# A change to a kernel

A Trainium2 kernel in raw Bass. Each change is traced through the code before it is run; then its result is given, and at the end why.

## The inputs

From the reference program:

~~~python
D_MODEL = 2048
BATCH = 1
SEQ = 256
DEPTH = 1
DEC_BATCH = 8
DEC_SEQ = 1
PAST_LEN = 256
PAGE_SIZE = 128
MIX_WIDTH = D_MODEL
ATT_WIDTH = MIX_WIDTH // 2
CONV_WIDTH = MIX_WIDTH - ATT_WIDTH
V_DIM = 128
N_ATT_HEADS = ATT_WIDTH // V_DIM
QK_HALF = V_DIM // 2
QK_DIM = 2 * QK_HALF
CONV_K = 3
N_GROUPS = 4
EXPERTS_PER_GROUP = 8
N_EXPERTS = N_GROUPS * EXPERTS_PER_GROUP
TOP_K = 2
D_EXPERT = D_MODEL // 4
MOE_BLOCK = 128
Q_BLOCK = 128
EPS = 1e-6
IN_COLS = 3 * ATT_WIDTH + 3 * CONV_WIDTH
kernel_name = "hybrid_diffattn_shortconv_hiermoe_step"
_drawn_inputs = setup_inputs
def setup_inputs(seed: int = 0) -> dict:
    key = jax.random.key(seed)
    ks = jax.random.split(key, 26)
    f32 = jnp.float32
    def nrm(k, shape, scale):
        return jax.random.normal(k, shape, f32) * scale
    n_pages = PAST_LEN // PAGE_SIZE
    n_used = DEC_BATCH * n_pages
    n_pool = n_used + max(1, n_used // 4)
    page_table = jax.random.permutation(ks[5], n_pool)[:n_used].reshape(DEC_BATCH, n_pages).astype(jnp.int32)
    return {
        "x_prompt": nrm(ks[0], (BATCH, SEQ, D_MODEL), 1.0),
        "x_sample": nrm(ks[1], (DEC_BATCH, DEC_SEQ, D_MODEL), 1.0),
        "cache_k": nrm(ks[2], (DEPTH, n_pool, PAGE_SIZE, N_ATT_HEADS, QK_DIM), 1.0),
        "cache_v": nrm(ks[3], (DEPTH, n_pool, PAGE_SIZE, N_ATT_HEADS, V_DIM), 1.0),
        "state_conv": nrm(ks[4], (DEPTH, DEC_BATCH, CONV_K - 1, CONV_WIDTH), 1.0),
        "page_table": page_table,
        "norm_mix": 1.0 + nrm(ks[6], (DEPTH, D_MODEL), 0.02),
        "w_in": nrm(ks[7], (DEPTH, D_MODEL, IN_COLS), D_MODEL ** -0.5),
        "g_q": 1.0 + nrm(ks[8], (DEPTH, QK_HALF), 0.02),
        "g_k": 1.0 + nrm(ks[9], (DEPTH, QK_HALF), 0.02),
        "lam_q1": nrm(ks[10], (DEPTH, QK_HALF), 0.1),
        "lam_k1": nrm(ks[11], (DEPTH, QK_HALF), 0.1),
        "lam_q2": nrm(ks[12], (DEPTH, QK_HALF), 0.1),
        "lam_k2": nrm(ks[13], (DEPTH, QK_HALF), 0.1),
        "g_sub": 1.0 + nrm(ks[14], (DEPTH, V_DIM), 0.02),
        "conv_w": nrm(ks[15], (DEPTH, CONV_K, CONV_WIDTH), CONV_K ** -0.5),
        "w_out": nrm(ks[16], (DEPTH, MIX_WIDTH, D_MODEL), MIX_WIDTH ** -0.5),
        "norm_ffn": 1.0 + nrm(ks[17], (DEPTH, D_MODEL), 0.02),
        "w_router_group": nrm(ks[18], (DEPTH, D_MODEL, N_GROUPS), D_MODEL ** -0.5),
        "b_router_group": nrm(ks[19], (DEPTH, N_GROUPS), 0.01),
        "w_router_expert": nrm(ks[20], (DEPTH, D_MODEL, N_EXPERTS), D_MODEL ** -0.5),
        "b_router_expert": nrm(ks[21], (DEPTH, N_EXPERTS), 0.01),
        "w_gate": nrm(ks[22], (DEPTH, N_EXPERTS, D_MODEL, D_EXPERT), D_MODEL ** -0.5),
        "w_up": nrm(ks[23], (DEPTH, N_EXPERTS, D_MODEL, D_EXPERT), D_MODEL ** -0.5),
        "w_down": nrm(ks[24], (DEPTH, N_EXPERTS, D_EXPERT, D_MODEL), D_EXPERT ** -0.5),
    }
def setup_inputs(seed=0):
    import zlib
    import numpy as np
    out = dict(_drawn_inputs(seed))
    spreads = {}
    factors = {'g_q': 3.228,
     'lam_q1': 5.193,
     'g_sub': 8.403,
     'b_router_group': 4.504,
     'b_router_expert': 26.83,
     'norm_ffn': 4.018}
    for name, (base, spread) in spreads.items():
        noise = np.random.default_rng([zlib.crc32(name.encode()), seed]).standard_normal(out[name].shape)
        drawn = base * np.exp(spread * noise) if base else spread * noise
        out[name] = __import__('jax').numpy.asarray(drawn.astype(out[name].dtype))
    for name, factor in factors.items():
        out[name] = (out[name] * factor).astype(out[name].dtype)
    return out
~~~

## The kernel

This version passes the check below. Parts that the changes do not touch are left out, as marked.

~~~python
from contextlib import ExitStack
import concourse.bass as bass
from concourse import mybir
F32 = mybir.dt.float32
I32 = mybir.dt.int32
ALU = mybir.AluOpType
ACT = mybir.ActivationFunctionType
AX = mybir.AxisListType
P = 128
D = 2048
KT = D // P
SEQ = 256
NB = 8
T = SEQ + NB
TT = 3
# ... lines 16 to 19 left out
CONV = D - ATT
# ... lines 21 to 27 left out
F = D // 4
# ... lines 29 to 32 left out
SLOTS = 8
UNIT = 4096
UC = UNIT // KT
TPU = UC // P
EG = 4
C = P // EG
NG = NE // EG
PASS_SLOTS = NE * C
MAXPASS = -(-T // C)
# ... lines 42 to 52 left out
COLUMN = {"q": 0, "k": ATT, "v": 2 * ATT, "B": 3 * ATT, "C": 3 * ATT + CONV, "X": 3 * ATT + 2 * CONV}
# ... lines 54 to 57 left out
PAGES_AT = [3, 3, 3, 3, 2, 2, 0, 0]
PAGES_BY = [sum(PAGES_AT[:i]) for i in range(CT + 1)]
NPAGES = NB * NPG
NIN = BCX + 3 * CT
# ... lines 62 to 68 stand in the diff
    CONST_AT[_name] = (_n, _n + _w)
    _n += _w
NCONST = _n
NFIRST = CONST_AT["fold"][0]
# ... lines 73 to 89 left out
MIX_BANKS = {s: (6, 7) for s in STEPS}
MIX_BANKS.update({(0, 0, EG - 1): (0, 1), (1, 0, EG - 1): (2, 5), (2, None, EG - 1): (4,), (1, 1, EG - 1): (3, 6)})
Y_ORDER = ([(0, g) for g in range(4)] + [(1, g) for g in range(2)] + [None]
           + [(1, g) for g in range(2, 4)] + [(2, g) for g in range(4)])
# ... lines 94 to 100 stand in the diff
    def add(self, ins):
        ins.then_inc(self.sem, 1)
        self.n += 1
    def wait(self):
        self.eng.wait_ge(self.sem, self.base + self.n)
    def do(self, ins):
        self.add(ins)
        self.wait()
def build(nc, ins, outs):
    ctx = ExitStack()
    with ctx:
        def sb(name, shape, dt=F32):
            return ctx.enter_context(nc.sbuf_tensor(name, shape, dt))
        def sem(name):
            return ctx.enter_context(nc.semaphore(name))
        ring = sb("ring", [P, SLOTS, UNIT])
        xa = sb("xa", [P, TT, D])
        bc = sb("bc", [P, 2 * KT * T])
        cat = sb("cat", [P, KT, T])
# ... lines 120 to 126 left out
        bank = [ctx.enter_context(nc.psum_tensor(f"bank{i}", [P, 512], F32)) for i in range(8)]
        def const(name):
            a, b = CONST_AT[name]
            return consts[:, a:b]
# ... lines 131 to 134 left out
        ident = const("ident")
        hT = bc[:, 0:KT * T].rearrange("p (k t) -> p k t", t=T)
        qkT = bc[:, KT * T:].rearrange("p (k t) -> p k t", t=T)
        vrow = xa[:, 0, :].rearrange("p (t c) -> p t c", t=2)
        qrows = xa[0:NB, 0, 0:ATT]
        tmp = xa[:, 1:3, :].rearrange("p a n -> p (a n)")
# ... lines 141 to 155 left out
        pvrows = xa[:, 0, 0:ATT]
        vT = [cat[:, 14 + i, :] for i in range(2)]
        kvstage = [cat[:, 11:14, :].rearrange("p k t -> p (k t)")[:, 384 * i:384 * i + 384] for i in range(2)]
# ... lines 159 to 169 left out
        ssum = piece(4)
        srstd = piece(4)
# ... lines 172 to 180 left out
        gffn = gains[:, :]
        rawrows = ring[:, SLOTS - 1, 0:256]
        lamraw = ring[:, SLOTS - 1, 256:256 + 4 * HALF]
        lamprod = ring[:, SLOTS - 1, 512:512 + HALF]
# ... lines 185 to 191 stand in the diff
        y0 = KT * T
        sqy = [bc[:, y0 + T * i:y0 + T * i + T] for i in range(2)]
        sacc = bc[:, y0 + 2 * T:y0 + 3 * T]
        h2s = bc[0:NB, y0:y0 + D]
# ... lines 196 to 208 left out
        second = [late("tri"), late("pad")[:, 0:P], const("blk")]
        catf = cat[:, :, :].rearrange("p k t -> p (k t)")
        h2 = catf[:, 0:2 * D].rearrange("p (t d) -> p t d", t=2)
        actT = catf[:, 2 * D:2 * D + P].rearrange("p (c s) -> p c s", c=FC)
# ... lines 213 to 221 left out
        gs, w_n, ew = (rt(TT) for _ in range(3))
        gex = rt(TT * GROUPS)
        lem, oh1, oh2, mask = (rt(TT * NE) for _ in range(4))
        before_ = rt(TT * NE)
        gtop, etop, eat = (rt(TT * 8) for _ in range(3))
        gidx, eidx = (rt(TT * 8).bitcast(mybir.dt.uint32) for _ in range(2))
        both4 = flat(4 * NE)
        both = both4[:, 0:TT * NE].rearrange("p (t e) -> p t e", t=TT)
# ... lines 230 to 234 left out
        cwork = flat(MAXPASS)
# ... lines 236 to 238 left out
        slot_full = [sem(f"slot_full{i}") for i in range(SLOTS)]
        x_in = [sem(f"x_in{i}") for i in range(TT)]
# ... lines 241 to 244 left out
        w0_half = sem("w0_half")
        zeroed = sem("zeroed")
        late_in = sem("late_in")
        wr_in = sem("wr_in")
# ... lines 249 to 255 stand in the diff
        sums1 = sem("sums1")
        spread_ready = sem("spread_ready")
        factors = sem("factors")
# ... lines 259 to 264 stand in the diff
        h_T = sem("h_T")
        h_ready = sem("h_ready")
        tile_done = sem("tile_done")
        squared = sem("squared")
# ... lines 269 to 372 left out
        def _(sp):
# ... lines 374 to 376 left out
            for t in range(2):
                sp.dma_start(xa[:, t, :], xp[t]).then_inc(x_in[t], 16)
            for n, (kind, u) in enumerate(FRONT):
                s = slot_of(n)
                if n == 0:
# ... lines 382 to 385 left out
                    sp.dma_start(consts[:, NFIRST:], ins["consts"][:, NFIRST:]).then_inc(consts2_in, 16)
                    continue
                if n == SLOTS - 3:
                    sp.dma_start(pages[:, :], ins["page_table"].rearrange("(o b) g -> o (b g)", o=1)).then_inc(pages_in, 16)
                    sp.wait_ge(h_ready, KT)
                    sp.wait_ge(act_step, 1)
                if n >= SLOTS:
                    used_wait(sp, n - SLOTS)
                if kind == "W":
                    sp.dma_start(ring[:, s, :].rearrange("p (k c) -> p k c", k=KT),
                                 w_out[:, :, u * UC:(u + 1) * UC]).then_inc(slot_full[s], 16)
                elif kind == "QB":
                    sp.wait_ge(q_stored, 16)
                    sp.dma_start(ring[:, s, :].rearrange("p (b c) -> p b c", b=4),
                                 qrows_dram[4 * u:4 * u + 4, :].partition_broadcast(P)).then_inc(slot_full[s], 16)
                elif kind in ("KP", "VP"):
                    if (kind, u) == ("KP", 0):
                        sp.wait_ge(pages_in, 16)
                    pool_rows = ins["cache_k" if kind == "KP" else "cache_v"].rearrange("l n s h c -> (l n) s (h c)")
                    for i in range(PPU):
                        j = u * PPU + i
                        page = sp.value_load(pages[0:1, j:j + 1], min_val=0, max_val=pool_rows.shape[0] - 1)
                        sp.dma_start(ring[:, s, i * ATT:(i + 1) * ATT],
                                     pool_rows[bass.ds(page, 1), :, :].rearrange("o s c -> s (o c)")
                                     ).then_inc(slot_full[s], 16)
                else:
                    c0 = COLUMN[kind] + u * UC
                    sp.dma_start(ring[:, s, :].rearrange("p (k c) -> p k c", k=KT),
                                 w_in[:, :, c0:c0 + UC]).then_inc(slot_full[s], 16)
            wg = ins["w_gate"].rearrange("l (g j) (p k) f -> (l g) p j (k f)", j=EG, k=KT)
            wu = ins["w_up"].rearrange("l (g j) (p k) f -> (l g) p j (k f)", j=EG, k=KT)
            wd = ins["w_down"].rearrange("l (g j) (p k) d -> (l g) p j (k d)", j=EG, k=FC)
            def stream_unit(g, j, i, s):
                half = i % 2
                src = (wg, wu, wd)[i // 2][bass.ds(g, 1), :, j, half * UNIT:(half + 1) * UNIT].rearrange("o p n -> p (o n)")
                sp.dma_start(ring[:, s, :], src).then_inc(slot_full[s], 16)
# ... lines 422 to 427 left out
            def group(g, it):
                for j in range(EG):
                    for i in range(UPE):
                        m = j * UPE + i
                        s = slot_of(NFRONT + m)
                        expert_used(m - SLOTS, it)
                        stream_unit(g, j, i, s)
            for m in range(UPG):
                s = slot_of(NFRONT + m)
                j, i = divmod(m, UPE)
                if m < SLOTS:
                    used_wait(sp, NFRONT + m - SLOTS)
                else:
                    expert_used(m - SLOTS, 0)
# ... lines 442 to 445 left out
            npass = sp.value_load(npass_sb[0:1, 0:1], min_val=1, max_val=MAXPASS)
# ... lines 447 to 457 left out
            for step in STEPS[-5:]:
                t, h, j = step
                if t == 2:
                    added(step, 0)
                    for n in range(4):
                        sp.dma_start(outs["y_sample"].rearrange("b o d -> b (o d)")[:, n * 512:(n + 1) * 512],
                                     xa[n * C:n * C + NB, 2, 0:512]).then_inc(y_stored, 16)
                    continue
                for n in (2 * h, 2 * h + 1):
                    added(step, n - 2 * h - 1)
                    cols = slice(512 * n, 512 * n + 512)
                    sp.dma_start(y[t][:, cols], xa[:, t, cols]).then_inc(y_stored, 16)
            sp.wait_ge(y_stored, 192)
            sp.wait_ge(state_stored, 16)
            sp.wait_ge(stored[0], STORED[0] + 16)
# ... lines 473 to 511 stand in the diff
                            "C": (c_copied, i + 1), "X": (u_ready, i + 1), "B": (conv_ready, i + 1),
                            "W": (y_copied, i + 1)}[kind]
                pe.wait_ge(s, value)
            def tile(n):
# ... lines 516 to 522 left out
                w = ring[:, front_at[unit][0], :].rearrange("p (k c) -> p k c", k=KT)
                order = range(KT)
                src = hT
                if kind == "W":
                    order = [*range(H, KT), *range(H)]
                    src = cat
# ... lines 529 to 540 left out
            def half_sums(t):
# ... lines 542 to 546 left out
                pe.matmul(bank[3][:, 0:T], const("blk"), sq[t % 2], start=True, stop=True).then_inc(summed, 1)
            def rows(t):
# ... lines 549 to 555 left out
                if t >= H:
                    for i in range(2):
                        pe.transpose(bank[4][:, i * P:i * P + P], src[:, i * P:i * P + P], ident)
                pe.transpose(bank[4][0:NB, 2 * P:3 * P], src[:, SEQ:T], ident).then_inc(rows_T, 1)
            def head_sums(h):
# ... lines 561 to 563 left out
                pe.matmul(bank[3][:, 0:SEQ], const("ones"), osq, start=True, stop=True).then_inc(o_summed, 1)
            def head_scores(h):
# ... lines 566 to 568 left out
                for q0, q1, b0 in ((P, SEQ, 0), (0, P, SEQ)):
# ... lines 570 to 574 left out
            def head_turn(h):
# ... lines 576 to 578 left out
                pe.transpose(bank[7][:, 0:P], diff[:, 2 * P:3 * P], ident)
                pe.transpose(bank[7][:, P:2 * P], diff[:, 0:P], ident)
                pe.transpose(bank[7][:, 2 * P:3 * P], diff[:, P:2 * P], ident).then_inc(diff_T, 1)
            def head_pv(h):
                pe.wait_ge(diffT_copied, h + 1)
                pe.wait_ge(v_rows, h + 1)
                pe.matmul(bank[7][:, 0:SEQ], vrow[:, 0, h * HD:(h + 1) * HD], diffT[:, 0:SEQ], start=True, stop=False)
                pe.matmul(bank[7][:, P:SEQ], vrow[:, 1, h * HD:(h + 1) * HD], diffT[:, SEQ:SEQ + P],
                          start=False, stop=True).then_inc(pv, 1)
            def sample_rows():
                pe.wait_ge(page_sum, NPAGES)
                pe.wait_ge(biased, H)
                for g in range(NPG):
                    pe.transpose(bank[5][:, g * PAGE:(g + 1) * PAGE],
                                 keysc[:, g, :, :, :].rearrange("p c h b -> p (c h b)"), ident)
                pe.wait_ge(self_ready, 1)
                pe.matmul(bank[6][:, 0:1], selfqk, const("ones")[:, 0:1], start=True, stop=True).then_inc(s_T, 1)
            def sample_keys():
# ... lines 597 to 600 left out
                pe.matmul(bank[6][:, 2 * H * NB:3 * H * NB], const("ones"), selfsel, start=True, stop=True).then_inc(s_pair, 1)
# ... lines 602 to 624 left out
            def sample_sums():
                pe.wait_ge(o_squared, H + 1)
                pe.matmul(bank[4][:, 0:H * NB], const("ones"), osq[:, 0:H * NB], start=True, stop=True).then_inc(o_summed, 1)
# ... lines 628 to 649 left out
            pe.transpose(bank[5][0:(2 + NB) * CT, 0:P], stash, ident).then_inc(stash_T, 1)
# ... lines 651 to 732 left out
            with pe.Fori(0, npass) as r:
                with pe.Fori(0, NG) as g:
                    it = r * NG + g
                    def weights(j, i):
# ... lines 737 to 739 left out
                        pe.wait_ge(slot_full[s], it * (16 * UPG // SLOTS) + (front_total[s] + 16 * before))
# ... lines 741 to 748 left out
                    def fold(x, src, copied, e):
                        pe.wait_ge(copied, e + 1)
                        for c in range(FC):
                            m = pe.matmul(bank[3][:, (x * FC + c) * C:(x * FC + c + 1) * C], src[:, c::FC], const("fold"),
# ... lines 753 to 774 left out
                    for j in range(EG):
# ... lines 776 to 805 left out
                        for t in range(TT):
                            for c in range(4):
                                m = pe.matmul(bank[5][c * C:(c + 1) * C, t * P:(t + 1) * P], gate[:, t, j * C:(j + 1) * C], ident,
# ... lines 809 to 826 left out
        @block.scalar
        def _(act):
            A = nc.scalar.activation
# ... lines 830 to 837 stand in the diff
                              (rawrows[:, P:2 * P], ins["state_conv"].rearrange("l b j (i p) -> (l b j i) p", p=P))):
# ... lines 839 to 864 stand in the diff
                n_vecs[0] += 1
            for i, name in enumerate(("lam_q1", "lam_k1", "lam_q2", "lam_k2")):
                vec(lamraw[:, i * HALF:(i + 1) * HALF], ins[name].partition_broadcast(P).rearrange("p l d -> p (l d)"))
            for c in range(2):
                vec(gqk[c * HALF:(c + 1) * HALF, 0:1], ins["g_q"].rearrange("l (d o) -> (l d) o", o=1))
                vec(gqk[c * HALF:(c + 1) * HALF, 1:2], ins["g_k"].rearrange("l (d o) -> (l d) o", o=1))
# ... lines 871 to 878 stand in the diff
            n_stored = [0, 0]
            def square(t):
                act.wait_ge(tile_done, t + 1)
                if t >= 2:
                    act.wait_ge(summed, t - 1)
                A(sq[t % 2], bank[t % 3][:, 0:T], ACT.Square).then_inc(squared, 1)
            def root(t):
# ... lines 886 to 888 left out
                A(rstd[t % 2], bank[3][:, 0:T], ACT.Sqrt, bias=const("eps")).then_inc(rooted, 1)
            def copy_v(h):
# ... lines 891 to 894 left out
                A(vT[t % 2], bank[t % 3][:, 0:T], ACT.Copy)
                A(vTs[:, h * NB:(h + 1) * NB], bank[t % 3][:, SEQ:T], ACT.Copy).then_inc(v_copied, 1)
            def rows_outgoing(t):
# ... lines 898 to 900 left out
                if t < H:
                    A(qrows[:, cols], bank[4][0:NB, 2 * P:3 * P], ACT.Copy).then_inc(rows_out, 1)
# ... lines 903 to 912 left out
                if t >= 2 * H:
                    A(vrow[:, :, cols], bank[4][:, 0:2 * P].rearrange("p (t c) -> p t c", t=2), ACT.Copy).then_inc(v_rows, 1)
                else:
                    A(stage[:, 0:2 * P], bank[4][:, 0:2 * P], ACT.Copy)
                A(stage[0:NB, 2 * P:3 * P], bank[4][0:NB, 2 * P:3 * P], ACT.Copy).then_inc(rows_out, 1)
# ... lines 918 to 927 left out
            def head_root(h, cols=SEQ):
# ... lines 929 to 931 left out
                A(ord_[:, 0:cols], bank[3 if h < H else 4][:, 0:cols], ACT.Sqrt, bias=const("eps"), scale=1.0 / HD).then_inc(o_rooted, 1)
            for n in range(NIN):
# ... lines 934 to 937 left out
                elif (n - BCX) % 3 == 0:
# ... lines 939 to 942 left out
                    A(ctmp, bank[n % 3][:, 0:T], ACT.Copy).then_inc(c_copied, 1)
# ... lines 944 to 950 left out
                if stage == 0 and 0 <= h < H:
                    act.wait_ge(biased, h + 1)
                    for x in range(4):
                        a, b = ((0, 256), (256, 512), (512, 640), (640, 768))[x]
                        A(prob[:, a:b], prob[:, a:b], ACT.Exp, bias=nmax[:, x:x + 1], accum_out=esum[:, x:x + 1]).then_inc(exped, 1)
                if stage == 1 and 0 <= h < H:
                    act.wait_ge(diff_T, h + 1)
                    A(diffT, bank[7][:, 0:3 * P], ACT.Copy).then_inc(diffT_copied, 1)
                if stage == 2 and 0 <= h < H:
                    act.wait_ge(pv, h + 1)
                    A(osq, bank[7][:, 0:SEQ], ACT.Square).then_inc(o_squared, 1)
                if n == SAMPLE0:
                    act.wait_ge(s_biased, 1)
                    A(rowsc, rowsc, ACT.Exp, bias=nmax[:, 0:1], accum_out=esum[:, 0:1]).then_inc(s_exped, 1)
                if n == SAMPLE0 + 3:
                    act.wait_ge(s_whole, 1)
                    A(osq[:, 0:H * NB], osamp[:, 0:H * NB], ACT.Square).then_inc(o_squared, 1)
# ... lines 968 to 975 left out
            A(outrows[0:(2 + NB) * CT, :], bank[5][0:(2 + NB) * CT, 0:P], ACT.Copy).then_inc(stash_out, 1)
# ... lines 977 to 982 left out
            for j in range(KT):
# ... lines 984 to 986 left out
                A(sqy[j % 2] if j else sacc, yT[:, j, :], ACT.Square).then_inc(y_squared, 1)
            n_turned = 0
            for at in Y_ORDER:
# ... lines 990 to 995 left out
                A(to, bank[Y_BANKS[n_turned % 4]][0:n, :].rearrange("p (q k) -> p k q", k=KT), ACT.Copy).then_inc(h2_ready, 1)
                n_turned += 1
                if n_turned == 1:
                    act.wait_ge(sums2, 1)
                    A(rms[:, 0:2], bank[3][:, P:P + 2], ACT.Sqrt, bias=const("eps"), scale=1.0 / D)
                    A(rms[0:NB, 2:3], bank[3][0:NB, P + 2:P + 3], ACT.Sqrt, bias=const("eps")[0:NB, :], scale=1.0 / D
                      ).then_inc(rms_ready, 1)
            def copy_rows(e, first=False):
# ... lines 1004 to 1006 left out
                A(xrow, bank[4][:, :], ACT.Copy).then_inc(xrow_copied, 1)
# ... lines 1008 to 1011 left out
            A(gex, gex, ACT.Exp).then_inc(gexed, 1)
            A(ew, ew, ACT.Exp).then_inc(gexed, 1)
            act.wait_ge(x2_zero, 1)
            for n in range(4):
                A(xa[n * C:n * C + NB, 2, 0:512].rearrange("p (q k) -> p q k", k=KT),
                  h2s.rearrange("p (k q) -> p q k", k=KT)[:, 32 * n:32 * n + 32, :], ACT.Copy).then_inc(xs_moved, 1)
            act.wait_ge(routed, 1)
            npass = act.value_load(npass_sb[0:1, 0:1], min_val=1, max_val=MAXPASS)
            with act.Fori(0, npass) as r:
                with act.Fori(0, NG) as g:
                    it = r * NG + g
                    for j in range(EG):
                        e = it * EG + j
                        act.wait_ge(g_done, e + 1)
                        A(g_sb, bank[0][:, :], ACT.Copy).then_inc(g_copied, 1)
# ... lines 1027 to 1029 left out
                        A(gateT, bank[5][:, 0:TT * P].rearrange("p (t s) -> p t s", t=TT), ACT.Copy).then_inc(gateT_copied, 1)
                        act.wait_ge(folded, e + 1)
                        A(actT, bank[3][:, 0:P].rearrange("p (c s) -> p c s", c=FC), ACT.Silu).then_inc(silu_done, 1)
                        act.wait_ge(down_done, e + 1)
                        A(ye, bank[2][:, :], ACT.Copy).then_inc(ye_copied, 1)
        @block.vector
# ... lines 1036 to 1071 stand in the diff
                st.do(V.tensor_tensor_reduce(lamprod, lamraw[:, 2 * i * HALF:(2 * i + 1) * HALF],
                                             lamraw[:, (2 * i + 1) * HALF:(2 * i + 2) * HALF], 1.0, 0.0,
                                             ALU.mult, ALU.add, lamv[:, i:i + 1]))
            V.tensor_scalar(gqk[:, 0:1], gqk[:, 0:1], HALF ** -0.5, None, ALU.mult).then_inc(act_step, 1)
# ... lines 1076 to 1080 left out
            st.do(V.tensor_tensor(lamv[:, 0:1], lamv[:, 2:3], const("neg_c1"), ALU.mult))
            st.do(V.tensor_tensor(lamv[:, 0:1], lamv[:, 0:1], const("c0"), ALU.add))
            def normalise(t):
                r = rstd[t % 2]
                dve.wait_ge(rooted, t + 1)
                st.do(V.reciprocal(r, r))
# ... lines 1087 to 1090 left out
            def page(j):
                b, g = divmod(j, NPG)
                dve.wait_ge(page_mul, j + 1)
                s, _ = front_at[("KP", j // PPU)]
                src = ring[:, s, (j % PPU) * ATT:(j % PPU + 1) * ATT].rearrange("p (h c d) -> p h c d", h=H, c=2)
                V.tensor_reduce(keysc[:, g, :, :, b].rearrange("p c h -> p h c"), src, AX.X, ALU.add).then_inc(page_sum, 1)
            def head_out(h):
                dve.wait_ge(o_rooted, h + 1)
                st.do(V.reciprocal(ord_, ord_))
                V.scalar_tensor_tensor(cat[:, h, 0:SEQ], bank[7][:, 0:SEQ], gsub[:, 1:2], ord_, ALU.mult, ALU.mult
                                       ).then_inc(o_ready, 1)
            def bias_scores(i):
# ... lines 1103 to 1105 left out
                for c in range(2):
                    st.add(V.scalar_tensor_tensor(prob[:, c * SEQ:(c + 1) * SEQ], const("dist"), SLOPES[i],
                                                  bank[5 + c][:, 0:SEQ], ALU.mult, ALU.add))
                for c in range(2):
                    st.add(V.scalar_tensor_tensor(prob[:, 512 + c * P:512 + (c + 1) * P], const("dist")[:, P:2 * P], SLOPES[i],
                                                  bank[5 + c][:, SEQ:SEQ + P], ALU.mult, ALU.add))
# ... lines 1112 to 1115 left out
            def difference(i):
# ... lines 1117 to 1119 left out
                st.do(V.reciprocal(rsum, esum))
# ... lines 1121 to 1127 left out
            def conv_input(i):
# ... lines 1129 to 1134 left out
                st.add(V.tensor_scalar(conv[:, 0:SEQ], upad[:, 0:SEQ], tap[0], None, ALU.mult))
                st.do(V.tensor_scalar(conv[:, SEQ:T], prev[:, :, 0, i], tap[0], None, ALU.mult))
                st.add(V.scalar_tensor_tensor(conv[:, 0:SEQ], upad[:, 1:SEQ + 1], tap[1], conv[:, 0:SEQ], ALU.mult, ALU.add))
                st.do(V.scalar_tensor_tensor(conv[:, SEQ:T], prev[:, :, 1, i], tap[1], conv[:, SEQ:T], ALU.mult, ALU.add))
                st.do(V.scalar_tensor_tensor(conv, upad[:, 2:T + 2], tap[2], conv, ALU.mult, ALU.add))
                st.add(V.tensor_copy(out[:, :, i], upad[:, SEQ:T + 2]))
            def conv_output(i):
# ... lines 1142 to 1146 left out
                V.tensor_tensor(cat[:, CT + i, :], conv, bank[n % 3][:, 0:T], ALU.mult).then_inc(conv_ready, 1)
            def self_scores():
                st.do(V.memset(selfqk, 0.0))
                for c in range(2):
                    q = slice(c * HALF, (c + 1) * HALF)
                    ins_ = V.tensor_tensor(selfqk[q, c * H * NB:(c + 1) * H * NB].rearrange("p (h b) -> p h b", h=H),
                                           qkT[q, 0:H, SEQ:T], qkT[q, H:2 * H, SEQ:T], ALU.mult)
# ... lines 1154 to 1157 left out
            def sample_max():
                dve.wait_ge(s_T, 1)
                st.add(V.scalar_tensor_tensor(rowsc[:, 0:PAST], const("kpos"), const("slope"), bank[5][:, 0:PAST], ALU.mult, ALU.add))
# ... lines 1161 to 1163 left out
                st.do(V.reciprocal(rsum[:, 0:1], esum[:, 0:1]))
                st.do(V.tensor_tensor(rsum[:, 0:1], rsum[:, 0:1], lamv[:, 0:1], ALU.mult))
                st.do(V.tensor_scalar(rowsc, rowsc, rsum[:, 0:1], None, ALU.mult))
                V.tensor_scalar(selfsel, const("sel"), rowsc[:, PAST:PAST + 1], None, ALU.mult).then_inc(s_probs, 1)
# ... lines 1168 to 1183 left out
                st.wait()
                V.tensor_tensor(osamp[:, 0:H * NB], selfsel, bank[3][:, 0:H * NB], ALU.add).then_inc(s_whole, 1)
            for n in range(NIN):
                if 1 <= n <= 2 * H:
# ... lines 1188 to 1194 stand in the diff
                if stage == 0:
                    if 0 <= h < H:
                        bias_scores(h)
                    if 1 <= h <= H:
# ... lines 1199 to 1220 left out
            st.do(V.reciprocal(ord_[:, 0:H * NB], ord_[:, 0:H * NB]))
            V.scalar_tensor_tensor(cat[:, 0:H, SEQ:T], osamp.rearrange("p (h b) -> p h b", h=H), gsub[:, 1:2],
# ... lines 1223 to 1292 left out
            V.tensor_tensor(gex, gex, srstd[:, 0:TT].unsqueeze(2).to_broadcast([P, TT, GROUPS]), ALU.mult).then_inc(gex_ready, 1)
# ... lines 1294 to 1302 left out
            def select(a, b, each):
                for t in range(TT):
                    st.add(V.tensor_scalar(second[t][:, a:b], iota[:, a:b], pos2[:, t:t + 1], None, ALU.is_equal))
                    st.do(V.tensor_scalar(sel[:, t, a:b], iota[:, a:b], pos1[:, t:t + 1], srstd[:, t:t + 1], ALU.is_equal, ALU.mult))
                    ins_ = V.scalar_tensor_tensor(sel[:, t, a:b], second[t][:, a:b], srstd[:, t:t + 1], sel[:, t, a:b],
# ... lines 1308 to 1321 left out
            st.do(V.tensor_scalar(cwork, const("kth"), cmax, None, ALU.is_lt))
# ... lines 1323 to 1331 left out
            st.do(V.reciprocal(w1.unsqueeze(2), w_n))
            st.do(V.tensor_tensor(w2.unsqueeze(2), w1.unsqueeze(2), ew, ALU.mult))
            dve.wait_ge(routed, 1)
            npass = dve.value_load(npass_sb[0:1, 0:1], min_val=1, max_val=MAXPASS)
            before = st.n
            with dve.Fori(0, npass) as r:
                with dve.Fori(0, NG) as g:
# ... lines 1339 to 1352 left out
                    def mix_adds(step):
# ... lines 1354 to 1356 left out
                        if t == 2:
                            V.tensor_tensor(xa[:, 2, 0:512], xa[:, 2, 0:512], bank[to[0]][:, :], ALU.add).then_inc(mix_added, 1)
                        else:
                            for n in (2 * h, 2 * h + 1):
                                cols = slice(n * 512, (n + 1) * 512)
                                V.tensor_tensor(xa[:, t, cols], xa[:, t, cols], bank[to[n % 2]][:, :], ALU.add).then_inc(mix_added, 1)
# ... lines 1363 to 1381 left out
                        mix_adds(step)
            assert st.n - before == LOOP_STEPS, st.n - before
        @block.gpsimd
# ... lines 1385 to 1391 stand in the diff
                b = j // NPG
                if j % PPU == 0:
                    arrived(pool, ("KP", j // PPU))
                if b % 4 == 0 and j % NPG == 0:
                    arrived(pool, ("QB", b // 4))
                s, _ = front_at[("KP", j // PPU)]
                sq_, _ = front_at[("QB", b // 4)]
                kp = ring[:, s, (j % PPU) * ATT:(j % PPU + 1) * ATT]
                G.tensor_tensor(kp, kp, ring[:, sq_, (b % 4) * ATT:(b % 4 + 1) * ATT], ALU.mult).then_inc(page_mul, 1)
# ... lines 1401 to 1408 left out
            G.memset(wrv, 0.0).then_inc(wr_zero, 1)
            G.memset(rbias, FAR).then_inc(wr_zero, 1)
            pool.wait_ge(wr_zero, 2)
            pool.dma_start(wrv[:, :, 0:GROUPS], ins["w_router_group"].rearrange("l (k p) e -> (l p) k e", p=P)).then_inc(wr_in, 16)
            pool.dma_start(wrv[:, :, RG:], ins["w_router_expert"].rearrange("l (k p) e -> (l p) k e", p=P)).then_inc(wr_in, 16)
            pool.dma_start(rbias[:, 0:GROUPS], ins["b_router_group"].partition_broadcast(P).rearrange("p l e -> p (l e)")
                           ).then_inc(wr_in, 16)
            pool.dma_start(rbias[:, RG:], ins["b_router_expert"].partition_broadcast(P).rearrange("p l e -> p (l e)")
                           ).then_inc(wr_in, 16)
            pool.wait_ge(wr_in, 64)
            G.tensor_tensor(wrv, wrv, gffnT.unsqueeze(2).to_broadcast([P, KT, RE]), ALU.mult).then_inc(wr_ready, 1)
            pool.wait_ge(o_ready, H + 1)
            G.memset(xa[:, 2, 0:512], 0.0).then_inc(x2_zero, 1)
            pool.dma_start(consts[:, late0:late0 + 512], ins["late"]).then_inc(late_in, 16)
            pool.wait_ge(xe_ready, 1)
            for t in range(2):
                for g in range(4):
                    G.tensor_copy(xa[:, t, 512 * g:512 * g + 512].rearrange("p (q k) -> p q k", k=KT),
# ... lines 1427 to 1431 left out
def _constants():
    import numpy as np
    c = np.zeros((P, NCONST), np.float32)
    def put(name, x):
        a, b = CONST_AT[name]
        c[:, a:b] = x
    r = np.arange(P)
    put("ident", np.eye(P))
    put("ones", 1.0)
    put("fold", np.tile(np.eye(C), (EG, 1)))
    put("blk", np.kron(np.eye(2), np.ones((HALF, HALF))) / HALF)
    put("sel", np.tile(np.eye(H * NB), (2, 1)))
    back = P + r[:, None] - np.arange(SEQ)[None, :]
    put("dist", np.where(back >= 0, -back, FAR))
    put("kpos", np.arange(PAST)[None, :] - PAST)
# ... lines 1447 to 1452 stand in the diff
    def put_late(name, x):
        a, b = LATE_AT[name]
        late[:, a:b] = x
    put_late("iota", r[None, :])
    put_late("tri", (r[:, None] < r[None, :]))
    put_late("group", (np.arange(NE) // EPG)[None, :])
    return {"consts": c, "late": late}
_OUTS = [("y_prompt", (1, SEQ, D)), ("y_sample", (NB, 1, D)), ("k_prompt", (1, 1, SEQ, H, HD)),
         ("v_prompt", (1, 1, SEQ, H, HD)), ("conv_prompt", (1, 1, 2, CONV)), ("k_sample", (1, NB, 1, H, HD)),
         ("v_sample", (1, NB, 1, H, HD)), ("conv_sample", (1, NB, 2, CONV))]
def kernel(**inputs):
    import numpy as np
# ... lines 1465 to 1467 left out
    arrays = {name: np.ascontiguousarray(a) for name, a in {**inputs, **_constants()}.items()}
    ins = {name: nc.dram_tensor(f"in_{name}", a.shape, mybir.dt.from_np(a.dtype), kind="ExternalInput").ap()
           for name, a in arrays.items()}
    outs = {name: nc.dram_tensor(f"out_{name}", shape, F32, kind="ExternalOutput").ap() for name, shape in _OUTS}
    build(nc, ins, outs)
    r = run_bass_kernel_spmd(nc, [{f"in_{name}": a for name, a in arrays.items()}], core_ids=[0])
    return tuple(r.results[0][f"out_{name}"] for name, _ in _OUTS)
~~~

## The check

Each version is built for the chip and then run in the instruction-level simulator with its race detector on. The run must end, and the outputs must be finite and agree with the reference within bounds. A version can fail by a data race, a semaphore race, a deadlock, NaN or inf, wrong values, a read of memory that it has not written, or a refusal by the build. The simulator fills memory that was never written with NaN and refuses most reads of bytes that still belong to an earlier tile.

## Change 1, to the kernel above

~~~diff
--- before.py
+++ after.py
@@ -62,7 +62,7 @@
 HEAD0 = 2 * H + 2
 SAMPLE0 = HEAD0 + 3 * H
 PPU = 4
-CONSTS = [("ident", P), ("ones", P), ("eps", 1), ("slope", 1), ("neg_c1", 1), ("c0", 1), ("kth", MAXPASS),
+CONSTS = [("ident", P), ("ones", P), ("eps", 1), ("slope", 1), ("neg_c1", 1), ("c0", 1), ("kth", MAXPASS), ("token", NB),
           ("fold", C), ("blk", P), ("sel", H * NB), ("dist", SEQ), ("kpos", PAST)]
 CONST_AT, _n = {}, 0
 for _name, _w in CONSTS:
@@ -94,7 +94,7 @@
 Y_BANKS = (4, 1, 2, 0)
 NY = 12
 X0_BANKS = (3, 4, 5, 6)
-X1_BANKS = (1, 2, 3, 4)
+X1_BANKS = (0, 1, 2, 3)
 class Steps:
     def __init__(self, eng, sem):
         self.eng, self.sem, self.n, self.base = eng, sem, 0, 0
@@ -185,7 +185,10 @@
         sqjunk = ring[:, SLOTS - 2, 0:D]
         spread = ring[:, SLOTS - 2, D:D + TT * P].rearrange("p (t c) -> p t c", t=TT)
         rstdB = ring[:, SLOTS - 3, D:D + T]
-        sqjunk2 = ring[:, SLOTS - 3, 0:D]
+        sqjunk2 = ring[:, SLOTS - 3, 0:P]
+        token_sums = ring[:, SLOTS - 3, P:P + NB]
+        cold = ring[:, SLOTS - 3, 2 * P:3 * P]
+        xs16 = xa[:, 2, 0:P]
         sqjunk3 = ring[:, SLOTS - 3, D + 512:D + 512 + D // 2]
         sqjunk4 = ring[:, SLOTS - 2, D + 512:D + 512 + D // 2]
         yT = hT
@@ -249,7 +252,7 @@
         wr_zero = sem("wr_zero")
         pages_in = sem("pages_in")
         x2_zero = sem("x2_zero")
-        x_clear = sem("x_clear")
+        cold_zero = sem("cold_zero")
         raw_T = sem("raw_T")
         raw_copied = sem("raw_copied")
         sums1_dve = sem("sums1_dve")
@@ -259,6 +262,9 @@
         factors_ready = sem("factors_ready")
         xT_copied = sem("xT_copied")
         xT_dve = sem("xT_dve")
+        token_ready = sem("token_ready")
+        token_summed = sem("token_summed")
+        token_rooted = sem("token_rooted")
         xT_stored = sem("xT_stored")
         xT_in = [sem("xT_in0"), sem("xT_in1")]
         sqrt1 = sem("sqrt1")
@@ -473,39 +479,36 @@
             sp.wait_ge(stored[1], STORED[1] + 16 * NB)
         @block.tensor
         def _(pe):
+            pe.wait_ge(cold_zero, 1)
+            for _ in range(10):
+                pe.matmul(bank[7][:, 0:P], cold, cold, start=True, stop=True)
             pe.wait_ge(consts_in, 16)
-            pe.wait_ge(x_in[0], 16)
-            for g in range(4):
-                for kk in range(4):
-                    k = 4 * g + kk
-                    m = pe.transpose(bank[X0_BANKS[g]][:, kk * P:(kk + 1) * P], xa[:, 0, k * P:(k + 1) * P], ident)
-                m.then_inc(h_T, 1)
-            pe.wait_ge(x_in[2], 16)
-            for k in range(KT):
-                m = pe.transpose(bank[0][:, k * NB:(k + 1) * NB], xa[0:NB, 2, k * P:(k + 1) * P], ident[0:NB, 0:NB])
-            m.then_inc(h_T, 1)
+            for t in range(2):
+                pe.wait_ge(x_in[t], 16)
+                for g in range(4):
+                    if t == 1 and g == 3:
+                        pe.wait_ge(xT_dve, 1)
+                    for kk in range(4):
+                        k = 4 * g + kk
+                        m = pe.transpose(bank[(X0_BANKS, X1_BANKS)[t][g]][:, kk * P:(kk + 1) * P], xa[:, t, k * P:(k + 1) * P], ident)
+                    m.then_inc(h_T, 1)
             pe.wait_ge(raw_in, 64)
             nr = 3 * CT + 2 * KT
             pe.transpose(bank[7][:, 0:nr], rawrows[0:nr, 0:P], ident[0:nr, 0:nr])
-            pe.transpose(bank[7][:, P:2 * P], rawrows[:, P:2 * P], ident).then_inc(raw_T, 1)
-            pe.wait_ge(x_in[1], 16)
-            for g in range(4):
-                if g >= 2:
-                    pe.wait_ge(xT_copied, g - 1)
-                for kk in range(4):
-                    k = 4 * g + kk
-                    m = pe.transpose(bank[X1_BANKS[g]][:, kk * P:(kk + 1) * P], xa[:, 1, k * P:(k + 1) * P], ident)
-                m.then_inc(h_T, 1)
+            pe.transpose(bank[7][:, P:2 * P], rawrows[:, P:2 * P], ident)
+            pe.wait_ge(x_in[2], 16)
+            pe.transpose(bank[7][:, 2 * P:3 * P], xs16, ident).then_inc(raw_T, 1)
             pe.wait_ge(spread_ready, 1)
-            pe.wait_ge(xT_dve, 1)
-            pe.matmul(bank[5][:, 0:P], const("ones"), spread[:, 0, :], start=True, stop=True)
-            pe.matmul(bank[5][:, SEQ:T], const("ones"), spread[:, 2, 0:NB], start=True, stop=True).then_inc(factors, 1)
+            pe.wait_ge(xT_dve, 2)
+            pe.matmul(bank[4][:, 0:P], const("ones"), spread[:, 0, :], start=True, stop=True)
+            pe.wait_ge(token_ready, 1)
+            pe.matmul(bank[4][:, SEQ:T], const("ones"), token_sums, start=True, stop=True).then_inc(factors, 1)
             pe.wait_ge(spread_ready, 2)
-            pe.wait_ge(xT_dve, 2)
-            pe.matmul(bank[6][:, 0:P], const("ones"), spread[:, 1, :], start=True, stop=True).then_inc(factors, 1)
+            pe.wait_ge(xT_dve, 3)
+            pe.matmul(bank[5][:, 0:P], const("ones"), spread[:, 1, :], start=True, stop=True).then_inc(factors, 1)
             def bank_free(n):
                 if n < 3:
-                    pe.wait_ge(xT_copied, 3 + n)
+                    pe.wait_ge(xT_copied, 1 + n)
                     return
                 kind, i = TILES[n - 3]
                 s, value = {"q": (qk_ready, i + 1), "k": (qk_ready, H + i + 1), "v": (v_copied, i + 1),
@@ -830,8 +833,7 @@
             act.dma_start(consts[:, 0:NFIRST], ins["consts"][:, 0:NFIRST]).then_inc(consts_in, 16)
             act.wait_ge(zeroed, 1)
             A(nmax[:, 1:2], nmax[:, 0:1], ACT.Sqrt)
-            act.wait_ge(x_clear, 1)
-            act.dma_start(xa[0:NB, 2, :], ins["x_sample"].rearrange("b o d -> b (o d)")).then_inc(x_in[2], 16)
+            act.dma_start(xs16, ins["x_sample"].rearrange("b o (k c) -> (b o k) c", c=P)).then_inc(x_in[2], 16)
             for part, src in ((rawrows[3 * CT + KT:3 * CT + 2 * KT, 0:P], ins["norm_mix"].rearrange("l (k p) -> (l k) p", p=P)),
                               (rawrows[3 * CT:3 * CT + KT, 0:P], ins["norm_ffn"].rearrange("l (k p) -> (l k) p", p=P)),
                               (rawrows[0:3 * CT, 0:P], ins["conv_w"].rearrange("l j (i p) -> (l j i) p", p=P)),
@@ -839,26 +841,29 @@
                 act.dma_start(part, src).then_inc(raw_in, 16)
             act.wait_ge(x_in[0], 16)
             A(sqjunk, xa[:, 0, :], ACT.Square, accum_out=ssum[:, 0:1]).then_inc(sums1, 1)
-            for g in range(2):
-                act.wait_ge(h_T, g + 1)
-                A(cat[:, 4 * g:4 * g + 4, 0:P], bank[X0_BANKS[g]].rearrange("p (k c) -> p k c", k=4), ACT.Copy).then_inc(xT_copied, 1)
             act.wait_ge(consts_in, 16)
             act.wait_ge(sums1, 1)
-            act.wait_ge(sums1_dve, 1)
-            A(srstd[:, 0:3:2], ssum[:, 0:3:2], ACT.Sqrt, bias=const("eps"), scale=1.0 / D).then_inc(sqrt1, 1)
+            A(srstd[:, 0:1], ssum[:, 0:1], ACT.Sqrt, bias=const("eps"), scale=1.0 / D).then_inc(sqrt1, 1)
             act.wait_ge(x_in[1], 16)
             A(sqjunk4, xa[:, 1, D // 2:], ACT.Square, accum_out=ssum[:, 3:4]).then_inc(sums1, 1)
-            act.wait_ge(h_T, 5)
-            A(cat[:, :, SEQ:T], bank[0][:, 0:KT * NB].rearrange("p (k b) -> p k b", k=KT), ACT.Copy).then_inc(xT_copied, 1)
-            act.wait_ge(sums1_dve, 3)
+            act.wait_ge(x_in[2], 16)
+            A(sqjunk2, xs16, ACT.Square, accum_out=ssum[:, 2:3]).then_inc(sums1, 1)
+            def copy_x1(g):
+                act.wait_ge(h_T, 5 + g)
+                A(cat[:, 4 * g:4 * g + 4, P:SEQ], bank[X1_BANKS[g]].rearrange("p (k c) -> p k c", k=4), ACT.Copy
+                  ).then_inc(xT_copied, 1)
+            act.wait_ge(sums1_dve, 2)
             A(srstd[:, 1:2], ssum[:, 1:2], ACT.Sqrt, bias=const("eps"), scale=1.0 / D).then_inc(sqrt1, 1)
+            copy_x1(0)
             act.wait_ge(raw_T, 1)
             A(rawT, bank[7][:, 0:3 * CT + 2 * KT], ACT.Copy)
+            A(cat[:, :, SEQ:T], bank[7][:, 2 * P:3 * P].rearrange("p (b k) -> p k b", k=KT), ACT.Copy).then_inc(raw_copied, 1)
+            act.wait_ge(factors, 1)
+            A(rstdB[:, SEQ:T], bank[4][:, SEQ:T], ACT.Sqrt, bias=const("eps"), scale=1.0 / D).then_inc(token_rooted, 1)
+            copy_x1(1)
+            copy_x1(2)
+            copy_x1(3)
             A(prevT, bank[7][:, P:2 * P], ACT.Copy).then_inc(raw_copied, 1)
-            for g in range(4):
-                act.wait_ge(h_T, 6 + g)
-                A(cat[:, 4 * g:4 * g + 4, P:SEQ], bank[X1_BANKS[g]].rearrange("p (k c) -> p k c", k=4), ACT.Copy
-                  ).then_inc(xT_copied, 1)
             n_vecs = [0]
             def vec(dst, src):
                 act.dma_start(dst, src).then_inc(vecs_in, 16)
@@ -871,8 +876,9 @@
             vec(gsub[:, 0:1], ins["g_sub"].rearrange("l (d o) -> (l d) o", o=1))
             vec(gffn, ins["norm_ffn"].rearrange("l (p k) -> (l p) k", k=KT))
             assert n_vecs[0] == VECS
-            act.wait_ge(xT_copied, 7)
-            act.wait_ge(xT_dve, 2)
+            act.wait_ge(xT_copied, 4)
+            act.wait_ge(raw_copied, 2)
+            act.wait_ge(xT_dve, 4)
             act.dma_start(xT_dram, cat[:, :, :]).then_inc(xT_stored, 16)
             act.wait_ge(act_step, 1)
             A(lamv[:, 0:2], lamv[:, 0:2], ACT.Exp).then_inc(act_step, 1)
@@ -1036,36 +1042,39 @@
         def _(dve):
             V = nc.vector
             st = Steps(dve, dve_step)
-            dve.wait_ge(x_in[2], 16)
-            V.tensor_tensor_reduce(sqjunk2, xa[:, 2, :], xa[:, 2, :], 1.0, 0.0, ALU.mult, ALU.add, ssum[:, 2:3]
-                                   ).then_inc(sums1_dve, 1)
-            for g in range(2, 4):
+            def copy_x0(g):
                 dve.wait_ge(h_T, g + 1)
                 V.tensor_copy(cat[:, 4 * g:4 * g + 4, 0:P], bank[X0_BANKS[g]].rearrange("p (k c) -> p k c", k=4)).then_inc(xT_dve, 1)
+            copy_x0(0)
+            copy_x0(1)
             dve.wait_ge(x_in[1], 16)
             V.tensor_tensor_reduce(sqjunk3, xa[:, 1, 0:D // 2], xa[:, 1, 0:D // 2], 1.0, 0.0, ALU.mult, ALU.add, ssum[:, 1:2]
                                    ).then_inc(sums1_dve, 1)
-            dve.wait_ge(sums1_dve, 2)
+            dve.wait_ge(sqrt1, 1)
+            st.do(V.reciprocal(srstd[:, 0:1], srstd[:, 0:1]))
+            V.tensor_scalar(spread[:, 0, :], ident, srstd[:, 0:1], None, ALU.mult).then_inc(spread_ready, 1)
+            dve.wait_ge(sums1_dve, 1)
             dve.wait_ge(sums1, 2)
             V.tensor_tensor(ssum[:, 1:2], ssum[:, 1:2], ssum[:, 3:4], ALU.add).then_inc(sums1_dve, 1)
-            dve.wait_ge(sqrt1, 1)
-            st.do(V.reciprocal(srstd[:, 0:3:2], srstd[:, 0:3:2]))
-            V.tensor_scalar(spread[:, 0, :], ident, srstd[:, 0:1], None, ALU.mult)
-            V.tensor_scalar(spread[:, 2, :], ident, srstd[:, 2:3], None, ALU.mult).then_inc(spread_ready, 1)
+            copy_x0(2)
+            dve.wait_ge(sums1, 3)
+            V.tensor_scalar(token_sums, const("token"), ssum[:, 2:3], None, ALU.mult).then_inc(token_ready, 1)
             dve.wait_ge(sqrt1, 2)
             st.do(V.reciprocal(srstd[:, 1:2], srstd[:, 1:2]))
             V.tensor_scalar(spread[:, 1, :], ident, srstd[:, 1:2], None, ALU.mult).then_inc(spread_ready, 1)
+            copy_x0(3)
             dve.wait_ge(factors, 1)
-            V.tensor_copy(rstdB[:, 0:P], bank[5][:, 0:P]).then_inc(factors_ready, 1)
-            V.tensor_copy(rstdB[:, SEQ:T], bank[5][:, SEQ:T]).then_inc(factors_ready, 1)
+            V.tensor_copy(rstdB[:, 0:P], bank[4][:, 0:P]).then_inc(factors_ready, 1)
+            dve.wait_ge(token_rooted, 1)
+            V.reciprocal(rstdB[:, SEQ:T], rstdB[:, SEQ:T]).then_inc(factors_ready, 1)
             dve.wait_ge(factors, 2)
-            V.tensor_copy(rstdB[:, P:SEQ], bank[6][:, 0:P]).then_inc(factors_ready, 1)
+            V.tensor_copy(rstdB[:, P:SEQ], bank[5][:, 0:P]).then_inc(factors_ready, 1)
             dve.wait_ge(factors_ready, 3)
             dve.wait_ge(raw_copied, 1)
-            dve.wait_ge(xT_dve, 2)
+            dve.wait_ge(xT_dve, 4)
             for k in range(KT):
                 if k % 4 == 0:
-                    dve.wait_ge(xT_copied, 4 + k // 4)
+                    dve.wait_ge(xT_copied, 1 + k // 4)
                 V.scalar_tensor_tensor(hT[:, k, :], cat[:, k, :], gmix[:, k:k + 1], rstdB, ALU.mult, ALU.mult).then_inc(h_ready, 1)
             dve.wait_ge(vecs_in, VECS * 16)
             for i in range(2):
@@ -1188,7 +1197,7 @@
                     normalise(n - 1)
                 if n == 2 * H + 1:
                     st.add(V.memset(upad[:, 0:2], 0.0))
-                    dve.wait_ge(raw_copied, 1)
+                    dve.wait_ge(raw_copied, 2)
                     dve.wait_ge(qk_ready, 2 * H)
                     self_scores()
                 h, stage = divmod(n - HEAD0, 3)
@@ -1385,7 +1394,7 @@
         def _(pool):
             G = nc.gpsimd
             G.memset(nmax[:, 0:1], 0.0).then_inc(zeroed, 1)
-            G.memset(xa[:, 2, :], 0.0).then_inc(x_clear, 1)
+            G.memset(cold, 0.0).then_inc(cold_zero, 1)
             pool.dma_start(outs["conv_sample"][0, :, 0, :], ins["state_conv"][0, :, 1, :]).then_inc(state_stored, 16)
             pool.wait_ge(h_ready, 1)
             def multiply_page(j):
@@ -1447,6 +1456,7 @@
     put("slope", np.tile(np.repeat(SLOPES, NB), 2)[:, None])
     put("neg_c1", -(r >= HALF)[:, None].astype(np.float32))
     put("c0", (r < HALF)[:, None])
+    put("token", np.kron(np.eye(NB), np.ones((KT, 1))))
     put("kth", C * np.arange(MAXPASS)[None, :])
     put("eps", EPS)
     late = np.zeros((P, 512), np.float32)
~~~

### Trace

1. The hunks, in order.
 - `CONSTS` gains `("token", NB)` ahead of `fold`.
 - `X1_BANKS` becomes (0, 1, 2, 3).
 - Ring slot 5 (`SLOTS - 3`): `sqjunk2` shrinks to columns 0:128, `token_sums` takes 128:136 and `cold` 256:384. `xs16` is `xa[:, 2, 0:128]`.
 - Semaphores: `x_clear` is replaced by `cold_zero`; `token_ready`, `token_summed` and `token_rooted` are added.
 - PE: ten cold matmuls to bank 7, x tiles 0 and 1 to banks 3-6 and 0-3, raw rows and `xs16` to bank 7, factors to banks 4 and 5, and `bank_free` uses `1 + n`.
 - ACT: x_sample load, sums, roots and copies are rearranged, and it roots bank 4's token columns.
 - DVE: all four `copy_x0`, `token_sums`, and factor reads from banks 4 and 5.
 - The prev wait becomes `raw_copied` 2, Pool clears `cold`, and `_constants` writes `token`.

2. Layout of the sample tokens. `"b o (k c) -> (b o k) c"` with c=128 gives row 16b+k, 128 rows in all, so `xs16` is wholly written. Its transpose puts column 16b+k of `bank[7][:, 256:384]` on partition c. `rearrange("p (b k) -> p k b", k=KT)` then sends it to `cat[c, k, 256+b]`, matching the other tiles' convention of channel 128k+c.

3. Sum of squares. `ssum[:, 2:3]` holds a per-row sum, and token is `kron(eye(8), ones(16,1))`, shape [128, 8]. Thus `token_sums[16b+k, b]` is that row's sum, and the all-ones matmul puts token b's total in column b on every partition. Sqrt with 1/D and eps, then reciprocal, gives the factor. `token` precedes `fold`, so it belongs to the `0:NFIRST` load. DVE reaches it after `sqrt1` 1, which ACT posts after `consts_in` 16. The values are right.

4. Ring overlap. Slot 5 holds 0:128, 128:136, 256:384, `rstdB` 2048:2312 and `sqjunk3` 2560:3584, all disjoint. SP's refill of that slot waits `h_ready` 16. The hT operations follow `factors` 2 on DVE, which follows the cold matmuls and the `token_sums` read in PE order. `sqjunk2` is covered by DVE's wait on `sums1` 3. `cold` is written by Pool before `cold_zero` 1, which PE awaits. No early refill is possible.

5. Was the removed clear of `xa[:, 2, :]` needed? The new reads of that tile touch only `xs16`, which DMA fills before `x_in[2]` 16. The printed late use is columns 0:512, cleared again under `x2_zero`. Other uses through `tmp` lie on left-out lines. No printed read needs the old zeros.

6. Can the waits cycle? PE, after x0 (`h_T` 1..4), fills banks 0, 1 and 2, then waits `xT_dve` 1, which DVE supplies from `copy_x0(0)` at `h_T` 1. DVE next needs `x_in[1]` and `sqrt1` 1; ACT gives `sqrt1` 1 after `sums1` 1. ACT posts `sums1` 2 and 3 with no DVE wait between them, then waits `sums1_dve` 2. DVE reaches that at its add. DVE then copies group 2, posts `token_ready`, takes `sqrt1` 2, posts `spread_ready` 2 and copies group 3. PE's first factor needs `spread_ready` 1, `xT_dve` 2 and `token_ready` 1, all available. ACT takes `h_T` 5, `raw_T` 1 and `factors` 1, then posts `token_rooted`, which DVE needs last. There is no cycle. `token_summed` is unused.

7. Bank reuse between PE and readers.
 - Tile 1 group 3 rewrites bank 3 after `xT_dve` 1, the completed copy of tile 0 group 0.
 - Factor 0 rewrites bank 4 after `xT_dve` 2, and factor 1 rewrites bank 5 after `xT_dve` 3, because the copies increment in order 0, 1, 2, 3.
 - `bank_free(0)`, `(1)`, `(2)` wait `xT_copied` 1, 2, 3, which are the copies of banks 0, 1, 2.
 - Bank 7's cold matmuls and transposes are on one engine, and the PSUM page of the Trainium skill has matmuls complete in program order. ACT reads only after `raw_T` 1.

8. Downstream counts. `raw_copied` 1 now follows `rawT` and the sample columns of `cat`; 2 follows `prevT`. DVE waits 1 before hT and 2 before the conv work. `xT_copied` `1 + k // 4` matches `copy_x1(0..3)`, with k=0 needing 1, k=8 needing 3 and k=12 needing 4. The `xT_dram` store waits 4, 2 and 4, covering all of `cat`. Each of these semaphores is raised by a single engine.

9. Two engines on bank 4. ACT runs `act.wait_ge(factors, 1)` and then `A(rstdB[:, SEQ:T], bank[4][:, SEQ:T], ACT.Sqrt, ...)`. DVE runs `dve.wait_ge(factors, 1)` and then `V.tensor_copy(rstdB[:, 0:P], bank[4][:, 0:P])`. Does anything order these two reads? Both pass on the same increment, from the token matmul. DVE's `token_rooted` wait stands after its copy, so it orders only the reciprocal and what follows it on DVE. ACT's preceding waits include `sums1_dve` 2 (DVE's add), `h_T` 5, `raw_T` 1 and `factors` 1; none of its preceding waits depends on DVE's bank 4 factor copy, whose increment is `factors_ready` 1. ACT never waits `factors_ready`. The reads are therefore unordered.

10. Does that matter, with disjoint columns and no write? Each operand spans all 128 partitions: bytes 0:512 and 1024:1056 of one 2 KiB bank. The Trainium skill's PSUM page says ScalarE-read against VectorE-read on one bank and quadrant raises `PSUM_COLLISION`, disjoint columns included, and can corrupt data. The old code read both factor slices of bank 5 on DVE, in queue order, so the pair is new. The SBUF destinations `rstdB` 0:128 and 256:264 do not overlap.

11. Could timing separate them regardless? DVE arrives after `copy_x0(3)`, a 512-column PSUM copy. ACT arrives after one copy, `rawT` and the sample copy. Both plausibly stand at `factors` 1 when it fires, and no semaphore keeps them apart.

12. Weighing. Layout, sums, counts, ring slots and PE bank reuse all close. One fault remains: the unordered ACT and DVE reads of bank 4 released by the same `factors` increment. It is a PSUM bank conflict by the hardware rule. What remains uncertain is whether the detector reports a conflict made of two reads. The forecast is a reported conflict on bank 4; failing that, the version would pass.

Verdict before the run: it fails with a data race (chance of passing: 36 in 100).

### Result

The version failed with a data race.

~~~text
PsumBankConflict: PSUM bank conflict (core 0): Activation READ(bank4) and the earlier DVE READ(bank4) both use PSUM bank 4, partitions 0-31, and nothing orders them: the earlier instruction is DVE instruction #13 and engine Activation is only synchronized with DVE instructions through #9.
Prior Instruction I-3860 : DVE TensorCopy wait:S[factors]>=1 out=[dt.float32@ring_set+22528:[[32768, 128], [1, 128]]] in=[dt.float32@bank4_set:[[512, 128], [1, 128]]]  update:S[factors_ready]++1
Current Instruction I-3227 : ACT Activation wait:S[factors]>=1 out=[dt.float32@ring_set+22784:[[32768, 128], [1, 8]]] in=[dt.float32@bank4_set+256:[[512, 128], [1, 8]], dt.float32@consts_set+256:[[1013, 128], [1, 1]], 0.00048828125, 0] func=ActivationFunctionType.Sqrt  update:S[token_rooted]++1
~~~

## Trying a fix

Steps 9 and 10 found this fault. The prior instruction, DVE's `TensorCopy`, and ACT's `Sqrt` both wait only for `factors` 1 and read bank 4; ACT is synchronized through DVE #9, while the copy is #13. A wait on the copy's `factors_ready` increment orders them.

~~~diff
--- before.py
+++ after.py
@@ -860,4 +860,5 @@
             A(cat[:, :, SEQ:T], bank[7][:, 2 * P:3 * P].rearrange("p (b k) -> p k b", k=KT), ACT.Copy).then_inc(raw_copied, 1)
             act.wait_ge(factors, 1)
+            act.wait_ge(factors_ready, 1)
             A(rstdB[:, SEQ:T], bank[4][:, SEQ:T], ACT.Sqrt, bias=const("eps"), scale=1.0 / D).then_inc(token_rooted, 1)
             copy_x1(1)
~~~

ACT's root now starts only after DVE's bank 4 copy has completed. The new risk is a cycle: the copy needs `sqrt1` 2, `sums1` 3 and `factors` 1, all supplied without a later ACT instruction, and DVE waits for `token_rooted` only after the copy. The second `factors_ready` increment follows that wait, so the count is safe. Other printed reads of banks 0 to 7 are ordered. What remains is a hidden use of the old zeros in `xa[:, 2, :]` on left-out lines. Chance of passing: 86 in 100.

The patched version passed the check.

The pass confirms that ACT's wait for `factors_ready` 1, behind DVE's bank 4 copy, closes the conflict without a cycle; the patched version was not run on a chip. The patch cures the fault and gives up the overlap of ACT's root, and of `copy_x1(1)` to `copy_x1(3)` behind it, with `copy_x0(3)`. Moving DVE's `token_rooted` wait ahead of its bank 4 copy would order the reads the other way. The forecast's doubt about `xa[:, 2, :]` rested on left-out lines.

## Why change 1 failed

The deciding rule is from the PSUM page of the Trainium skill: two engines may not use one bank and quadrant at once, even for reads of disjoint columns. Before the change DVE read both slices, so the two reads were on one engine and this rule did not apply to them. The page measured ScalarE-read with VectorE-read raising `PSUM_COLLISION`, mostly with wrong data, so on a chip either can follow when the reads overlap in time.

The trace in hindsight. The forecast was right: steps 9 and 10 decided it. The run settles the doubt in step 12 whether "the detector reports a conflict made of two reads": it does.

One step is false in a detail. Step 6 says `token_rooted` is what "DVE needs last"; after it DVE still waits `factors` 2. No cycle follows, since PE's second factor needs only `spread_ready` 2 and `xT_dve` 3 beyond the first, and DVE posts both earlier.

Step 5 left other uses through `tmp` to unprinted lines. The patched version keeps the clear removed and passes, so that doubt is settled for the check.

To carry over. When a change moves one of two accesses to one PSUM bank and quadrant to another engine, check that semaphores order the two, even if both are reads on disjoint columns; one increment that releases both engines does not.
